# A change to a kernel

A Trainium2 kernel in Tile. Each change is traced through the code before it is run; then its result is given, and at the end why.

## The inputs

From the reference program:

~~~python
D_MODEL = 1024
BATCH = 1
SEQ = 1024
DEPTH = 2
N_A_LAYERS = DEPTH // 2
N_B_LAYERS = DEPTH - N_A_LAYERS
GLA_HEADS = 4
GLA_KEY_DIM = D_MODEL // 2
GLA_VAL_DIM = D_MODEL
GLA_HK = GLA_KEY_DIM // GLA_HEADS
GLA_HV = GLA_VAL_DIM // GLA_HEADS
GLA_GATE_RANK = 16
GLA_GATE_NORM = 16.0
GLA_CHUNK = 64
A_PROJ = 2 * GLA_KEY_DIM + 2 * GLA_VAL_DIM + GLA_GATE_RANK
SWA_HEAD_DIM = 64
SWA_Q_HEADS = D_MODEL // SWA_HEAD_DIM
SWA_GROUP = 8
SWA_KV_HEADS = SWA_Q_HEADS // SWA_GROUP
WINDOW = 128
BLOCK = 128
KV_PROJ = 2 * SWA_KV_HEADS * SWA_HEAD_DIM
REL_BUCKETS = 32
REL_MAX_DIST = 128
D_FF = 4 * D_MODEL
EPS = 1e-6
NEG = -1e30
kernel_name = "yoco_gla_swa_sink_hybrid"
_drawn_inputs = setup_inputs
def setup_inputs(seed: int = 0) -> dict:
    key = jax.random.key(seed)
    ks = jax.random.split(key, 20)
    f32 = jnp.float32
    def w(k, shape, fan_in, scale=1.0):
        return jax.random.normal(k, shape, f32) * (scale * fan_in ** -0.5)
    def gain(k, shape):
        return 1.0 + 0.02 * jax.random.normal(k, shape, f32)
    return {
        "x": jax.random.normal(ks[0], (BATCH, SEQ, D_MODEL), f32),
        "a_w_in": w(ks[1], (N_A_LAYERS, D_MODEL, A_PROJ), D_MODEL),
        "a_w_gk2": w(ks[2], (N_A_LAYERS, GLA_GATE_RANK, GLA_KEY_DIM), GLA_GATE_RANK),
        "a_b_gk": 0.1 * jax.random.normal(ks[3], (N_A_LAYERS, GLA_KEY_DIM), f32),
        "a_onorm": gain(ks[4], (N_A_LAYERS, GLA_HV)),
        "a_w_out": w(ks[5], (N_A_LAYERS, GLA_VAL_DIM, D_MODEL), GLA_VAL_DIM),
        "kv_norm": gain(ks[6], (D_MODEL,)),
        "w_kv": w(ks[7], (D_MODEL, KV_PROJ), D_MODEL),
        "b_w_q": w(ks[8], (N_B_LAYERS, D_MODEL, SWA_Q_HEADS * SWA_HEAD_DIM), D_MODEL),
        "b_sinks": 0.5 * jax.random.normal(ks[9], (N_B_LAYERS, SWA_Q_HEADS), f32),
        "b_w_out": w(ks[10], (N_B_LAYERS, SWA_Q_HEADS * SWA_HEAD_DIM, D_MODEL), D_MODEL),
        "rel_table": 0.5 * jax.random.normal(ks[11], (REL_BUCKETS, SWA_Q_HEADS), f32),
        "ln_mix": gain(ks[12], (DEPTH, D_MODEL)),
        "ln_mlp": gain(ks[13], (DEPTH, D_MODEL)),
        "w_up": w(ks[14], (DEPTH, D_MODEL, D_FF), D_MODEL),
        "w_down": w(ks[15], (DEPTH, D_FF, D_MODEL), D_FF, scale=0.5),
        "ln_final": gain(ks[16], (D_MODEL,)),
    }
def setup_inputs(seed=0):
    import zlib
    import numpy as np
    out = dict(_drawn_inputs(seed))
    spreads = {}
    factors = {'a_onorm': 5.334, 'kv_norm': 8.0, 'b_sinks': 23.581, 'ln_mlp': 3.782, 'ln_final': 8.064}
    for name, (base, spread) in spreads.items():
        noise = np.random.default_rng([zlib.crc32(name.encode()), seed]).standard_normal(out[name].shape)
        drawn = base * np.exp(spread * noise) if base else spread * noise
        out[name] = __import__('jax').numpy.asarray(drawn.astype(out[name].dtype))
    for name, factor in factors.items():
        out[name] = (out[name] * factor).astype(out[name].dtype)
    return out
~~~

## The kernel

This version passes the check below. Parts that the changes do not touch are left out, as marked.

~~~python
import math
from contextlib import ExitStack
import concourse.bass as bass
import concourse.tile as tile
from concourse import mybir
from concourse.masks import make_identity
from concourse._compat import with_exitstack
F32 = mybir.dt.float32
F32R = mybir.dt.float32r
U32 = mybir.dt.uint32
U8 = mybir.dt.uint8
AF = mybir.ActivationFunctionType
ALU = mybir.AluOpType
P = 128
D = 1024
T = 1024
NT = T // P
KD = D // P
HALF = 512
# ... lines 20 to 23 left out
FF = 4096
NF = FF // P
HEADS = 16
HD = 64
# ... lines 28 to 40 left out
def kernel_body(
    ctx: ExitStack,
    tc: tile.TileContext,
    x, a_w_in, a_w_gk2, a_b_gk, a_onorm, a_w_out, kv_norm, w_kv, b_w_q, b_sinks,
    b_w_out, rel_table, ln_mix, ln_mlp, w_up, w_down, ln_final, one_hot, out,
):
    nc = tc.nc
    const = ctx.enter_context(tc.tile_pool(name="const", bufs=1))
    raws = ctx.enter_context(tc.tile_pool(name="raws", bufs=3))
    wts = ctx.enter_context(tc.tile_pool(name="wts", bufs=12))
    acts = ctx.enter_context(tc.tile_pool(name="acts", bufs=36))
    stats = ctx.enter_context(tc.tile_pool(name="stats", bufs=24))
    dram = ctx.enter_context(tc.tile_pool(name="dram", bufs=1, space=bass.MemoryType.DRAM))
    psum = ctx.enter_context(tc.tile_pool(name="psum", bufs=2, space=bass.MemoryType.PSUM))
    def raw_block(shape, name):
        return raws.tile(shape, F32, tag="raw", name=name)
    def wt_block(shape, name):
        return wts.tile(shape, F32R, tag="wt", name=name)
    def act_block(shape, name, dt=F32):
        return acts.tile(shape, dt, tag="act", name=name)
    def stat(name, n=8):
        return stats.tile([P, n], F32, tag="stat", name=name)
    def bank(tag, name, shape=None):
        return psum.tile(shape or [P, HALF], F32, tag=tag, name=name)
# ... lines 65 to 69 left out
    def transpose(*args):
        ins = nc.tensor.transpose(*args)
        if pinned["PE"]:
            tc.keep_in_program_order(ins)
    nc.scalar.preload_act_table_set("natural_log_exp_and_others")
    ident = const.tile([P, P], F32, name="ident")
    make_identity(nc, ident)
    def split(src, shape, name, alloc, lo_eng):
        hi = alloc(shape, f"{name}_hi")
        lo = alloc(shape, f"{name}_lo")
        nc.scalar.copy(hi, src)
        lo_eng.tensor_sub(lo, src, hi.bitcast(F32))
        return hi, lo
    def mm3(ps, lhs, rhs, first, last, **kw):
        matmul(ps, lhsT=lhs[0], rhs=rhs[0], start=first, stop=False, **kw)
        matmul(ps, lhsT=lhs[0], rhs=rhs[1], start=False, stop=False, **kw)
        matmul(ps, lhsT=lhs[1], rhs=rhs[0], start=False, stop=last, **kw)
    def rstd_of(ss, n, name):
        v = stat(f"{name}_v", 1)
        r = stat(f"{name}_r", 1)
# ... lines 90 to 94 left out
        nc.vector.tensor_scalar(t, t, -0.5, 1.5, ALU.mult, ALU.add)
        nc.vector.tensor_mul(r, r, t)
        return r
    def gain_rows(vec, name):
        g = act_block([P, D], name)
        nc.sync.dma_start(g, vec.partition_broadcast(P))
# ... lines 101 to 108 stand in the diff
            return self.part(k, half, 0, HALF)
        def tok(self, k, t):
            return self.part(k, t // 4, (t % 4) * P, (t % 4 + 1) * P)
    def scaled(h, gain, name):
        hs = act_block([P, D], f"{name}_hs")
        ss = stat(f"{name}_ss", 1)
        nc.scalar.activation(hs, h, AF.Square, accum_out=ss)
        r = rstd_of(ss, D, name)
        if gain is None:
            nc.gpsimd.tensor_scalar(hs, h, r, 1.0, ALU.mult, ALU.mult)
        else:
            nc.vector.scalar_tensor_tensor(hs, h, r, gain, ALU.mult, ALU.mult)
        return hs
    def norm_tile(hn, t, h, gain, name):
# ... lines 123 to 128 stand in the diff
                k = q * 4 + j
                transpose(ps[:, j * P:(j + 1) * P], hs[:, k * P:(k + 1) * P], ident)
            pv = ps.rearrange("p (k c) -> p k c", k=4)
            for j in range(2):
                src = pv[:, 2 * j:2 * j + 2, :]
                hi = hn.hi[half][2 * q + j][:, :, c:c + P]
                nc.scalar.copy(hi, src)
                nc.vector.tensor_sub(hn.lo[half][2 * q + j][:, :, c:c + P], src, hi.bitcast(F32))
    def load_cols(w, c0, c1, name):
        raw = raw_block([P, KD, c1 - c0], f"{name}_raw")
        nc.sync.dma_start(raw, w[:, c0:c1].rearrange("(k p) c -> p k c", p=P))
        return raw
    def load_rows(w, k, name):
        raw = raw_block([P, D], f"{name}_raw")
        nc.sync.dma_start(raw, w[k * P:(k + 1) * P, :])
        return raw
    def proj_weights(w, name, k0, k1, in_acts):
        parts = []
        for k in range(k0, k1):
            alloc = (lambda s, nm: act_block(s, nm, F32R)) if k in in_acts else wt_block
            parts.append(split(load_rows(w, k, f"{name}{k}"), [P, D], f"{name}{k}", alloc,
# ... lines 150 to 153 left out
    hn = Normed("hna")
    x_in = {}
    def x_load(t, alloc):
        x_in[t] = alloc([P, D], f"x{t}")
        nc.sync.dma_start(x_in[t], xv[t * P:(t + 1) * P, :])
    x_load(0, act_block)
    g_mix0 = gain_rows(ln_mix[0], "g_mix0")
    x_load(1, act_block)
    def x_norm(t):
        norm_tile(hn, t, x_in[t], g_mix0, "na")
# ... lines 164 to 166 left out
    for t in range(2, 4):
        x_load(t, act_block)
    gla_ctx = ExitStack()
    small = gla_ctx.enter_context(tc.tile_pool(name="gla", bufs=3))
    glr_raw = raw_block([P, KD, 16], "glr_raw")
    nc.sync.dma_start(glr_raw, w_in[:, 3072:3088].rearrange("(k p) c -> p k c", p=P))
    glr_w = small.tile([P, KD, 32], F32R, name="glr_w", bufs=1)
    gk2_raw = raw_block([32, 512], "gk2_raw")
# ... lines 175 to 177 left out
    glrT = act_block([P, T], "glrT", F32R)
# ... lines 179 to 182 left out
    not_first = small.tile([P, HALF], U8, name="not_first", bufs=1)
# ... lines 184 to 190 left out
    for i in range(2):
        a = small.tile([P, P], F32, name=f"attn_sb{i}", bufs=1)
        nc.gpsimd.memset(a, 0.0)
        attn_sb.append(a)
    def glr_part(half, c0, c1):
        ps = bank("x2", f"glr_ps{half}_{c0}")[:32, 0:c1 - c0]
        for k in range(KD):
            hi, lo = hn.part(k, half, c0, c1)
            matmul(ps, lhsT=glr_w[:, k, :], rhs=hi, start=(k == 0), stop=False)
            matmul(ps, lhsT=glr_w[:, k, :], rhs=lo, start=False, stop=(k == KD - 1))
        s = slice(half * HALF + c0, half * HALF + c1)
# ... lines 202 to 206 left out
    class Head:
# ... lines 208 to 212 left out
        def decay(self, half):
            h = self.h
            s = slice(half * HALF, (half + 1) * HALF)
            t1, t2, t3 = (e[:, s] for e in self.e)
# ... lines 217 to 241 left out
    def og_split(t, tags=("x2", "x2")):
        ogT = (act_block([P, KD, P], f"ogTh{t}", F32R), act_block([P, KD, P], f"ogTl{t}", F32R))
        for q in range(2):
# ... lines 245 to 249 left out
            hi = ogT[0][:, q * 4:(q + 1) * 4, :]
# ... lines 251 to 255 left out
    def vg_weights(h):
        parts = []
        for q in range(4):
            raw = raw_block([P, 2, 512], f"wvg{h}_{q}_raw")
            rows = w_in[q * 256:(q + 1) * 256, :]
# ... lines 261 to 280 left out
    hs = {t: scaled(x_in[t], g_mix0, f"na{t}") for t in (2, 3)}
    ps_qk = []
    for half in range(2):
        ps_qk.append([bank("mm", f"q0_{half}"), bank("sc", f"k0_{half}")])
        for i in range(2):
            c0, c1 = i * 256, (i + 1) * 256
# ... lines 287 to 304 left out
    for h in range(GLA_HEADS):
# ... lines 306 to 324 left out
        for e, src in enumerate((qtv[:, :, 0, :], q_odd)):
# ... lines 326 to 345 left out
            sg = small.tile([P, 256], F32, tag="s1", name=f"sg{h}_{n}")
# ... lines 347 to 354 left out
        def inner(n, v, sg):
# ... lines 356 to 363 left out
            ah = small.tile([P, 2, P], F32R, tag="at", name=f"ah{h}_{n}", bufs=1)
            nc.scalar.copy(ah[:, 0], at)
            nc.vector.tensor_sub(ah[:, 1], at, ah[:, 0].bitcast(F32))
            v2 = (v[:, 0], v[:, 1])
            po = bank("x2", f"o{h}_{n}", [P, 256])
            mm3(po, (ah[:, 0], ah[:, 1]), v2, True, n == 0)
            if n > 0:
                ts = slice(n * P, (n + 1) * P)
                mm3(po, (qp[:, ts], ql[:, ts]), state["split"], False, True)
            if n + 1 < NT:
                pst = bank("tp", f"st{h}_{n}", [P, 256])
# ... lines 375 to 382 left out
                nc.scalar.copy(sh[:, 0], s_new)
                nc.vector.tensor_sub(sh[:, 1], s_new, sh[:, 0].bitcast(F32))
                state.update(full=s_new, split=(sh[:, 0], sh[:, 1]))
# ... lines 386 to 391 left out
        kn = [act_block([P, NT, P], f"kn{h}_{i}", F32R) for i in range(2)]
        for q in range(2):
            ps = bank("tp", f"kn{h}_{q}")
            for j in range(4):
                n = q * 4 + j
                transpose(ps[:, j * P:(j + 1) * P], kp[:, n * P:(n + 1) * P], ident)
            ks = slice(q * 4, (q + 1) * 4)
            pv = ps.rearrange("p (k c) -> p k c", k=4)
            nc.scalar.copy(kn[0][:, ks, :], pv)
            nc.vector.tensor_sub(kn[1][:, ks, :], pv, kn[0][:, ks, :].bitcast(F32))
        for n in range(1, NT):
# ... lines 403 to 405 left out
        if h == GLA_HEADS - 1:
            og_first = og_split(0, ("sc", "mm"))
        inner(NT - 1, *prev)
    gla_ctx.close()
    def proj_tile(lhs, wo, h, name, ks):
        ps = [bank(("mm", "sc")[half], f"{name}_{half}") for half in range(2)]
        k0 = ks[0][0]
        for kk in ks:
            for half in range(2):
                s = slice(half * HALF, (half + 1) * HALF)
# ... lines 416 to 418 left out
        for half in range(2):
            s = slice(half * HALF, (half + 1) * HALF)
            nc.vector.tensor_add(h[:, s], h[:, s], ps[half])
    K_ALL = (range(0, 3), range(3, KD))
    class Blocks:
        NAMES = ("b11", "b21", "b22", "t1", "t2", "t3", "t4")
        def __init__(self, name):
            self.name, self.tiles = name, {}
        def alloc(self, op, j):
            self.tiles[op, j] = [act_block([P, 2, HALF], f"{self.name}_{op}{w}{j}", F32R) for w in ("h", "l")]
        def cols(self, op, k):
            return tuple(z[:, k % 2, :] for z in self.tiles[op, k // 2])
        def first_half(self, t, hs):
            if t == 0:
# ... lines 433 to 438 stand in the diff
                for i in range(4):
                    k = q * 4 + i
                    transpose(ps[:, i * P:(i + 1) * P], hs[:, k * P:(k + 1) * P], ident)
                pv = ps.rearrange("p (k c) -> p k c", k=4)
                for j in range(2):
# ... lines 444 to 449 stand in the diff
                for op in ("b22", "t1", "t2", "t3", "t4"):
                    self.alloc(op, j)
# ... lines 452 to 481 stand in the diff
        for t in range(NT):
            if t < len(begun):
                ht = begun[t]
            else:
                ht = act_block([P, D], f"{name}h{t}")
                nc.sync.dma_start(ht, res_of(t))
            lhs = nxt
            if t + 1 < NT:
                nxt = lhs_of(t + 1)
            proj_tile(lhs, wo, ht, f"{name}{t}", K_ALL[1:] if t < len(begun) else K_ALL)
            nc.sync.dma_start(mlp.h_in[t * P:(t + 1) * P, :], ht)
# ... lines 493 to 504 stand in the diff
        PAIRS = NF // 2
        GROUPS = (3, 3, 3, 3, 2, 2)
# ... lines 507 to 525 stand in the diff
            for f in (2 * p, 2 * p + 1):
                r = self.extra([P, KD, P], f"wu{self.layer}_{f}")
# ... lines 528 to 534 stand in the diff
                st["s"] = [raw_block([P, 2, 4, P], f"s{self.layer}_{p}_{i}") for i in range(2)]
                s1, s2, s3, s4 = (z[:, i] for z in st["s"] for i in range(2))
                nc.vector.tensor_add(s1, a21, a22)
                nc.vector.tensor_sub(s2, s1, a11)
                nc.vector.tensor_sub(s3, a11, a21)
                nc.vector.tensor_sub(s4, a12, s2)
            src = {"a11": a11, "a12": a12, "a22": a22}.get(op)
# ... lines 542 to 559 stand in the diff
            self.up_c11(st)
        def up_c1(self, st):
            nc.scalar.copy(st["u"][0][:, 0:HALF], st["x"])
        def up_c11(self, st):
            c11 = st["u"][0][:, 0:HALF]
            nc.vector.tensor_add(c11, c11, st["z"])
        def up(self, p):
            ly = self.layer
            begun = p in self.pairs
# ... lines 569 to 580 stand in the diff
            nc.scalar.copy(u2[:, hi], y)
            self.up_product(x, self.up_op(p, "s2"), "t2", False, False)
            nc.scalar.copy(u1[:, hi], x)
            if not begun:
                st["z"] = bank("x2", f"uz{ly}_{p}")
                self.up_product(st["z"], self.up_op(p, "a12"), "b21", True, True)
                self.up_c11(st)
            self.up_product(x, self.up_op(p, "s3"), "t3", False, False)
            nc.vector.tensor_add(u2[:, hi], u2[:, hi], x)
            self.up_product(y, self.up_op(p, "s4"), "b22", False, True)
            nc.vector.tensor_add(u1[:, hi], u1[:, hi], y)
            self.up_product(x, self.up_op(p, "a22"), "t4", False, True)
# ... lines 593 to 646 stand in the diff
                a, b = pr.ops(prod, alloc)
                mm3(ps, (a[:, 0, s], a[:, 1, s]), (b[:, 0, :], b[:, 1, :]), first and i == 0,
                    i == len(pairs) - 1, skip_group_check=not (first and last))
        def gather(self, j, row, col, ps):
            h = self.hres[row * 4 + j][:, col * HALF:(col + 1) * HALF]
            nc.vector.tensor_add(h, h, ps)
# ... lines 653 to 662 stand in the diff
                pairs = [self.Pair(self, p) for p in range(p0, p0 + n)]
                p0 += n
                if p0 < self.PAIRS:
                    x = [bank(("mm", "sc")[j // 2], f"dx{ly}_{g}_{j}") for j in range(4)]
                    order = (("p1", x, True, (0, 0)), ("p2", z, g == 0, None), ("p6", x, False, (0, 1)),
# ... lines 668 to 680 stand in the diff
                            if to:
                                self.gather(j, *to, b)
                    continue
                before_last()
# ... lines 685 to 711 stand in the diff
        nc.sync.dma_start(oh, one_hot)
        rel = act_block([BUCKETS, HEADS], "rel")
        nc.sync.dma_start(rel, rel_table)
        ps = bank("x2", "band_ps")
        matmul(ps[:HEADS, 0:P], lhsT=rel, rhs=oh, start=True, stop=True)
# ... lines 717 to 724 stand in the diff
    gq = const.tile([P, KD, 1], F32, name="gq")
    nc.sync.dma_start(gq, ln_mix[1].rearrange("(k p o) -> p k o", p=P, o=1), allow_slow_non_contiguous=True)
    gkv = const.tile([P, KD, 1], F32, name="gkv")
# ... lines 728 to 737 stand in the diff
            mm3(ps, (w[0][:, k, :], w[1][:, k, :]), hn.cols(k, half), k == 0, k == KD - 1)
# ... lines 739 to 746 stand in the diff
        kv["v_st"] = [wt_block([P, NT, P], f"v_st{g}") for g in range(2)]
        kv["vT"] = act_block([P, T], "vT")
    def k_proj(half):
        s = slice(half * HALF, (half + 1) * HALF)
        ps = proj_T(kv["wk"], half, "mm", f"kT{half}")
        for g in range(2):
            src = ps[g * HD:(g + 1) * HD, :]
            hi, lo = kv["k_hi"][g], kv["k_lo"][g]
            for r in range(2):
                nc.scalar.copy(hi[r * HD:(r + 1) * HD, s], src)
            for r in range(2):
                nc.vector.tensor_sub(lo[r * HD:(r + 1) * HD, s], src, hi[g * HD:(g + 1) * HD, s].bitcast(F32))
    def v_proj(half):
        ps = proj_T(kv["wv"], half, "mm", f"vT{half}")
        nc.scalar.copy(kv["vT"][:, half * HALF:(half + 1) * HALF], ps)
    def v_turn(half):
        pt = bank("tp", f"vt{half}")
        for j in range(4):
            n = half * 4 + j
            transpose(pt[:, j * P:(j + 1) * P], kv["vT"][:, n * P:(n + 1) * P], ident)
        pv = pt.rearrange("p (k c) -> p k c", k=4)
        for g in range(2):
            v = kv["v_st"][g][:, half * 4:(half + 1) * 4, :]
            nc.scalar.copy(v[:, :, 0:HD], pv[:, :, g * HD:(g + 1) * HD])
            nc.vector.tensor_sub(v[:, :, HD:P], pv[:, :, g * HD:(g + 1) * HD], v[:, :, 0:HD].bitcast(F32))
    build_bias()
    hs_c = {}
# ... lines 774 to 783 stand in the diff
    turn_tile(hn, 5, hs_c[5], "nc")
# ... lines 785 to 794 stand in the diff
    def q_alloc(t):
        return [act_block([P, T], f"qs{t}_{i}", F32R) for i in range(2)]
    def q_mm(ps, w, half, ks, pin=False):
        for k in ks:
            pinned["PE"] = pin and k == ks[0]
            mm3(ps, (w[0][:, k, :], w[1][:, k, :]), hn.cols(k, half), k == 0, k == KD - 1)
        pinned["PE"] = False
    def q_out(ps, st, half):
        s = slice(half * HALF, (half + 1) * HALF)
        for i in range(2):
            own = slice(i * HD, (i + 1) * HD)
            oth = slice((1 - i) * HD, (2 - i) * HD)
            nc.scalar.copy(st[i][own, s], ps[own, :])
            nc.vector.tensor_sub(st[i][oth, s], ps[own, :], st[i][own, s].bitcast(F32))
    neg_sinks = const.tile([P, HEADS, 1], F32, name="neg_sinks")
    nc.vector.tensor_scalar(neg_sinks, sinks, -1.0, None, ALU.mult)
    UNIT = 2
    STEPS = NT * NT
# ... lines 813 to 816 left out
    def score(s, st, bias):
        t, n = divmod(s, NT)
        g = t // 4
        if s % UNIT == 0:
            u = s // UNIT
            units[u] = {"s": act_block([P, UNIT, 2, 2 * P], f"s{u}")}
            for nm in ("mx", "sm", "nm", "es"):
                units[u][nm] = stat(f"{nm}{u}", 2 * UNIT).rearrange("p (j i) -> p j i", i=2)
        un, j = unit_of(s)
        c0 = P if n == 0 else 0
        ps = bank("sc", f"sc{s}", [P, 2, 2 * P])
        keys = slice((n - 1) * P + c0, (n + 1) * P)
        for i in range(2):
            q = st[i][:, n * P:(n + 1) * P]
            matmul(ps[:, i, c0:], lhsT=q, rhs=kv["k_hi"][g][:, keys], start=True, stop=False)
            matmul(ps[:, i, c0:], lhsT=q, rhs=kv["k_lo"][g][:, keys], start=False, stop=True)
            nc.vector.tensor_tensor_reduce(
                out=un["s"][:, j, i, c0:], in0=ps[:, i, c0:], in1=bias[:, i, c0:], scale=HD ** -0.5,
                scalar=NEG, op0=ALU.add, op1=ALU.max, accum_out=un["mx"][:, j, i:i + 1])
        if j == UNIT - 1:
            ns = neg_sinks[:, 2 * t:2 * t + 2, :].rearrange("p i o -> p o i").broadcast_to([P, UNIT, 2])
            nc.vector.scalar_tensor_tensor(un["nm"], un["mx"], -1.0, ns, ALU.mult, ALU.min)
            nc.vector.tensor_sub(un["es"], un["nm"], ns)
            nc.scalar.activation(un["es"], un["es"], AF.Exp)
    def soft(s):
        un, j = unit_of(s)
        c0 = P if s % NT == 0 else 0
        for i in range(2):
            row = un["s"][:, j, i, c0:]
            nc.scalar.activation(row, row, AF.Exp, bias=un["nm"][:, j, i:i + 1], accum_out=un["sm"][:, j, i:i + 1])
# ... lines 847 to 849 left out
    def weigh(s):
        un, j = unit_of(s)
        c0 = P if s % NT == 0 else 0
        for i in range(2):
            row = un["s"][:, j, i, c0:]
            nc.gpsimd.tensor_scalar(row, row, un["sm"][:, j, i:i + 1], 1.0, ALU.mult, ALU.mult)
    def turn(s):
        un, j = unit_of(s)
        nk = 1 if s % NT == 0 else 2
        pt = bank("tp", f"pt{s}", [P, 2, 2, P])
        for c in range(nk):
            for i in range(2):
                col = P - c * P
                transpose(pt[:, c, i, :], un["s"][:, j, i, col:col + P], ident)
        pT = wt_block([P, 2, 2, 2 * P], f"pT{s}")
        src = pt[:, 0:nk].rearrange("p c i q -> p c (i q)")
        nc.scalar.copy(pT[:, 0, 0:nk], src)
        nc.vector.tensor_sub(pT[:, 1, 0:nk], src, pT[:, 0, 0:nk].bitcast(F32))
        p_tiles[s] = pT
    def value(s):
        t, n = divmod(s, NT)
# ... lines 871 to 873 left out
        po = bank("x2", f"av{s}", [P, 2 * P])
        for c in range(nk):
            for w in range(2):
                matmul(po, lhsT=kv["v_st"][g][:, n - c, :], rhs=pT[:, w, c, :],
                                 start=(c == 0 and w == 0), stop=(c == nk - 1 and w == 1))
        tmp = small.tile([HD, 2 * P], F32, tag="s1", name=f"avl{s}")
        nc.scalar.copy(tmp, po[HD:P, :])
        for i in range(2):
            nc.vector.tensor_add(oT[n][i * HD:(i + 1) * HD, t, :], po[0:HD, i * P:(i + 1) * P], tmp[:, i * P:(i + 1) * P])
    qw = {0: q_weights(0)}
    q_cur = q_alloc(0)
    for half in range(2):
        ps = bank("mm", f"qT0_{half}")
        q_mm(ps, qw[0], half, range(KD))
# ... lines 888 to 894 left out
    bias = None
# ... lines 896 to 900 left out
    def begin_out(t, k):
        if k == 0:
            ht = act_block([P, D], f"boh{t}")
            nc.sync.dma_start(ht, h_d[t * P:(t + 1) * P, :])
            begun.append(ht)
            hl = wt_block([P, 2, 3, P], f"oTa{t}")
            nc.scalar.copy(hl[:, 0], oT[t][:, 0:3, :])
            nc.gpsimd.tensor_sub(hl[:, 1], oT[t][:, 0:3, :], hl[:, 0].bitcast(F32))
            ahead[t] = hl, [bank("mm", f"boa{t}_{half}") for half in range(2)]
        hl, ps = ahead[t]
        for half in range(2):
            s = slice(half * HALF, (half + 1) * HALF)
# ... lines 913 to 915 left out
            if k == 2:
                nc.vector.tensor_add(begun[t][:, s], begun[t][:, s], ps[half])
    L_SOFT, L_WEIGH, L_TURN, L_VALUE = 2, 4, 5, 6
    for s in range(STEPS + L_VALUE):
        if s < STEPS:
# ... lines 921 to 927 stand in the diff
                k = len(wo)
                wo += proj_weights(b_w_out[0], "bwo", k, k + 1, ())
            if n == W_AT and t + 2 < NT:
                qw[t + 2] = q_weights(t + 2)
            score(s, q_cur, bias)
# ... lines 933 to 938 left out
        if s < STEPS and t + 1 < NT:
            half, q = divmod(n, 4)
            if q == 0:
                q_ps = bank("mm", f"qT{t + 1}_{half}")
# ... lines 943 to 945 left out
        f = s - (STEPS - NT)
# ... lines 947 to 950 left out
        if s < STEPS and n == NT - 1:
            q_cur = q_nxt
    swa_ctx.close()
    wo += proj_weights(b_w_out[0], "bwo", len(wo), KD, (6, 7))
    g_mlp1 = gain_rows(ln_mlp[1], "g_mlp1")
    mlp1 = Mlp(1)
    def o_split(t):
        k0 = 3 if t < AHEAD else 0
        return split(oT[t][:, k0:, :], [P, KD - k0, P], f"oTs{t}", lambda s, nm: act_block(s, nm, F32R), nc.gpsimd)
    mix_out(o_split(0), o_split, wo, lambda t: h_d[t * P:(t + 1) * P, :], g_mlp1, "bo", mlp1, begun)
    g_fin = []
    halves = [slice(0, HALF), slice(HALF, D)]
    def finish1(t):
        h = mlp1.hres[t]
        y = act_block([P, D], f"y{t}")
        ss = stat(f"fin{t}_ss", 2)
        for i, s in enumerate(halves):
            nc.scalar.activation(y[:, s], h[:, s], AF.Square, accum_out=ss[:, i:i + 1])
        for i, s in enumerate(halves):
            nc.vector.tensor_mul(y[:, s], h[:, s], g_fin[0][:, s])
        tot = stat(f"fin{t}_tot", 1)
        nc.vector.tensor_add(tot, ss[:, 0:1], ss[:, 1:2])
        r = rstd_of(tot, D, f"fin{t}")
        nc.vector.tensor_scalar(y[:, halves[0]], y[:, halves[0]], r, None, ALU.mult)
        nc.scalar.activation(y[:, halves[1]], y[:, halves[1]], AF.Copy, scale=r)
# ... lines 976 to 981 stand in the diff
def kernel(**inputs):
    import numpy as _np
    import concourse.bacc as _bacc
    import concourse.tile as _tile
    from concourse import mybir as _mybir
# ... lines 987 to 989 left out
    for name in _INS + ["one_hot"]:
        a = bucket_one_hot() if name == "one_hot" else _np.ascontiguousarray(inputs[name])
        arrays[f"in_{name}_dram"] = a
        args.append(nc.dram_tensor(f"in_{name}_dram", a.shape, _mybir.dt.from_np(a.dtype), kind="ExternalInput").ap())
    for i, (shape, dtype) in enumerate(_OUTS):
        dt = _mybir.dt.from_np(_np.dtype(dtype))
        args.append(nc.dram_tensor(f"out_{i}_dram", shape, dt, kind="ExternalOutput").ap())
# ... lines 997 to 1001 left out
~~~

## The check

Each version is built for the chip and then run in the instruction-level simulator with its race detector on. The run must end, and the outputs must be finite and agree with the reference within bounds. A version can fail by a data race, a semaphore race, a deadlock, NaN or inf, wrong values, a read of memory that it has not written, or a refusal by the build. The simulator fills memory that was never written with NaN and refuses most reads of bytes that still belong to an earlier tile. Tile gives a tile its slot at its first write; tiles of one tag take their slots in the order in which the code first writes them, while other ready work may be reordered; a deadlock over slots is found when the kernel is built.

## Change 1, to the kernel above

~~~diff
--- before.py
+++ after.py
@@ -101,8 +101,11 @@
         return g
     class Normed:
         def __init__(self, name):
-            self.hi, self.lo = ([[act_block([P, 2, HALF], f"{name}_{w}{i}_{j}", F32R) for j in range(KD // 2)]
-                                 for i in range(2)] for w in ("hi", "lo"))
+            self.name, self.hi, self.lo = name, {}, {}
+        def alloc(self, half):
+            if half not in self.hi:
+                for w, z in (("hi", self.hi), ("lo", self.lo)):
+                    z[half] = [act_block([P, 2, HALF], f"{self.name}_{w}{half}_{j}", F32R) for j in range(KD // 2)]
         def part(self, k, half, c0, c1):
             return tuple(z[half][k // 2][:, k % 2, c0:c1] for z in (self.hi, self.lo))
         def cols(self, k, half):
@@ -123,6 +126,7 @@
         turn_tile(hn, t, scaled(h, gain, f"{name}{t}"), name)
     def turn_tile(hn, t, hs, name):
         half, c = t // 4, (t % 4) * P
+        hn.alloc(half)
         for q in range(2):
             ps = bank("tp", f"{name}{t}_tp{q}")
             for j in range(4):
@@ -433,6 +437,7 @@
                 for op in ("b11", "b21"):
                     for j in range(2):
                         self.alloc(op, j)
+                self.raw = [act_block([P, 2, HALF], f"{self.name}_r{j}") for j in range(2)]
             s = slice(t * P, (t + 1) * P)
             for q, op in enumerate(("b11", "b21")):
                 ps = bank("tp", f"{self.name}{t}_tp{q}")
@@ -444,6 +449,8 @@
                     hi, lo = self.tiles[op, j]
                     src = pv[:, 2 * j:2 * j + 2, :]
                     nc.scalar.copy(hi[:, :, s], src)
+                    if q == 0:
+                        nc.scalar.copy(self.raw[j][:, :, s], src)
                     nc.vector.tensor_sub(lo[:, :, s], src, hi[:, :, s].bitcast(F32))
         def second_half(self, i, j, hs):
             if i == 0:
@@ -452,30 +459,36 @@
             c = slice(i * 256, (i + 1) * 256)
             pq = []
             for q in range(2):
-                ps = bank("tp", f"{self.name}b{i}{j}_tp{q}", [P, 2, 2, P])
+                ps = bank(("tp", "sc")[q], f"{self.name}b{i}{j}_tp{q}", [P, 2, 2, P])
                 for a in range(2):
                     k = 4 * q + 2 * j + a
                     for t in range(2):
-                        transpose(ps[:, a, t, :], hs[2 * i + t][:, k * P:(k + 1) * P], ident)
+                        transpose(ps[:, a, t, :], hs[4 + 2 * i + t][:, k * P:(k + 1) * P], ident)
                 pq.append(ps.rearrange("p a t c -> p a (t c)"))
-            p12, p22 = pq
-            hi, lo = ([self.tiles[op, j][w][:, :, c] for op in self.NAMES] for w in range(2))
-            h11, l11, h21, l21 = (z.bitcast(F32) for z in (hi[0], lo[0], hi[1], lo[1]))
-            ta = raw_block([P, 2, 2, 256], f"{self.name}ta{i}{j}")
-            tb = raw_block([P, 2, 2, 256], f"{self.name}tb{i}{j}")
-            t1, t2, t3, t4 = ta[:, 0], ta[:, 1], tb[:, 0], tb[:, 1]
-            nc.vector.tensor_sub(t1, p12, h11)
-            nc.scalar.copy(t3, p12)
-            nc.scalar.copy(hi[2], p22)
-            nc.vector.tensor_sub(t1, t1, l11)
-            nc.vector.tensor_sub(t2, p22, t1)
-            nc.vector.tensor_sub(t3, p22, t3)
-            nc.vector.tensor_sub(lo[2], p22, hi[2].bitcast(F32))
-            nc.gpsimd.tensor_sub(t4, h21, t2)
-            nc.gpsimd.tensor_add(t4, t4, l21)
-            for n, z in enumerate((t1, t2, t3, t4)):
-                nc.scalar.copy(hi[3 + n], z)
-                (nc.vector if n == 3 else nc.gpsimd).tensor_sub(lo[3 + n], z, hi[3 + n].bitcast(F32))
+            p1, p2 = pq
+            (_, h21, h22, h1, h2, h3, h4), (_, l21, l22, l1, l2, l3, l4) = (
+                [self.tiles[op, j][w][:, :, c] for op in self.NAMES] for w in range(2))
+            r11 = self.raw[j][:, :, c]
+            tmp = raw_block([P, 2, 2, 256], f"{self.name}ta{i}{j}")
+            b12, t1 = tmp[:, 0], tmp[:, 1]
+            v = nc.vector
+            nc.scalar.copy(b12, p1)
+            nc.scalar.copy(h22, p2)
+            v.tensor_sub(p1, p1, r11)
+            v.tensor_sub(l22, p2, h22.bitcast(F32))
+            v.tensor_sub(p2, p2, b12)
+            nc.scalar.copy(h3, p2)
+            nc.scalar.copy(t1, p1)
+            nc.scalar.copy(h1, p1)
+            v.tensor_sub(l3, p2, h3.bitcast(F32))
+            v.tensor_add(p2, p2, r11)
+            nc.gpsimd.tensor_sub(l1, t1, h1.bitcast(F32))
+            nc.scalar.copy(h2, p2)
+            v.tensor_sub(l2, p2, h2.bitcast(F32))
+            v.tensor_sub(p2, h21.bitcast(F32), p2)
+            v.tensor_add(p2, p2, l21.bitcast(F32))
+            nc.scalar.copy(h4, p2)
+            v.tensor_sub(l4, p2, h4.bitcast(F32))
     def mix_out(first, lhs_of, wo, res_of, gain, name, mlp, begun=()):
         nxt = first
         hs = {}
@@ -493,12 +506,13 @@
             hs[t] = scaled(ht, gain, f"{name}n{t}")
             if 0 < t <= NT // 2:
                 mlp.blocks.first_half(t - 1, hs.pop(t - 1))
-        hs = [hs[t] for t in range(NT // 2, NT)]
-        mlp.up_begin(0)
-        mlp.blocks.second_half(0, 0, hs)
+            if t == 6:
+                mlp.blocks.second_half(0, 0, hs)
+        mlp.up_begin(0, "mm")
         mlp.blocks.second_half(1, 0, hs)
-        mlp.up_begin(1)
+        mlp.up_begin(1, "mm")
         mlp.blocks.second_half(0, 1, hs)
+        mlp.up_begin(2, "x2")
         mlp.blocks.second_half(1, 1, hs)
     wo += proj_weights(a_w_out[0], "wo", 3, KD, (KD - 1,))
     class Mlp:
@@ -507,19 +521,18 @@
         def __init__(self, layer):
             self.layer = layer
             self.h_in = dram.tile([T, D], F32, name=f"hm{layer}")
-            self.u = dram.tile([FF, T], F32, name=f"u{layer}")
+            self.u_ops = dram.tile([self.PAIRS, 3, P, 2, HALF], F32, name=f"uo{layer}")
+            self.u_sums = dram.tile([self.PAIRS, 2, P, 2, HALF], F32, name=f"us{layer}")
             self.blocks = Blocks(f"hb{layer}")
             self.pairs = {}
             self.ctx = ExitStack()
             self.more = self.ctx.enter_context(tc.tile_pool(name=f"mlp{layer}", bufs=4, reuse_waits="tile"))
-        def extra(self, shape, name):
-            return self.more.tile(shape, F32, tag="more", name=name)
-        def lo_engine(self):
-            return nc.gpsimd
-        def op_split(self, src, shape, name, alloc, lo_eng):
+        def extra(self, shape, name, dt=F32):
+            return self.more.tile(shape, dt, tag="more", name=name)
+        def op_split(self, src, shape, name, alloc):
             op = alloc([P, 2] + shape, name)
             nc.scalar.copy(op[:, 0], src)
-            lo_eng.tensor_sub(op[:, 1], src, op[:, 0].bitcast(F32))
+            nc.vector.tensor_sub(op[:, 1], src, op[:, 0].bitcast(F32))
             return op
         def up_load(self, p):
             raw = []
@@ -528,7 +541,7 @@
                 nc.sync.dma_start(r, w_up[self.layer][:, f * P:(f + 1) * P].rearrange("(k p) c -> p k c", p=P))
                 raw.append(r)
             return raw
-        def up_op(self, p, op, alloc=None):
+        def up_op(self, p, op):
             st = self.pairs[p]
             (a11, a12), (a21, a22) = ((r[:, 0:4, :], r[:, 4:8, :]) for r in st["raw"])
             if op == "s1":
@@ -542,18 +555,17 @@
             if src is None:
                 n = int(op[1]) - 1
                 src = st["s"][n // 2][:, n % 2]
-            return self.op_split(src, [4, P], f"{op}_{self.layer}_{p}", alloc or wt_block, nc.gpsimd)
+            return self.op_split(src, [4, P], f"{op}_{self.layer}_{p}", wt_block)
         def up_product(self, ps, a, op, first, last):
             for k in range(4):
                 mm3(ps, (a[:, 0, k, :], a[:, 1, k, :]), self.blocks.cols(op, k), first and k == 0, k == 3,
                     skip_group_check=not (first and last))
-        def up_begin(self, p):
+        def up_begin(self, p, tag):
             ly = self.layer
             st = self.pairs[p] = {"raw": self.up_load(p)}
-            alloc = lambda s, nm: act_block(s, nm, F32R)
-            ops = [self.up_op(p, op, alloc) for op in ("a11", "a12")]
-            st["x"], st["z"] = bank("mm", f"ux{ly}_{p}"), bank("x2", f"uz{ly}_{p}")
-            st["u"] = [act_block([P, T], f"u{ly}_{p}_{i}") for i in range(2)]
+            ops = [self.up_op(p, op) for op in ("a11", "a12")]
+            st["x"], st["z"] = bank(tag, f"ux{ly}_{p}"), bank("x2", f"uz{ly}_{p}")
+            st["u"] = [act_block([P, T], f"u{ly}_{p}_0")]
             self.up_product(st["x"], ops[0], "b11", True, False)
             self.up_c1(st)
             self.up_product(st["z"], ops[1], "b21", True, True)
@@ -569,12 +581,13 @@
             if not begun:
                 st = self.pairs[p] = {"raw": self.up_load(p)}
                 a11 = self.up_op(p, "a11")
-                st["u"] = [act_block([P, T], f"u{ly}_{p}_{i}") for i in range(2)]
+                st["u"] = [act_block([P, T], f"u{ly}_{p}_0")]
                 st["x"] = bank("mm", f"ux{ly}_{p}")
                 self.up_product(st["x"], a11, "b11", True, False)
                 self.up_c1(st)
             st = self.pairs[p]
             lo, hi = slice(0, HALF), slice(HALF, T)
+            st["u"].append(act_block([P, T], f"u{ly}_{p}_1"))
             u1, u2 = st["u"]
             x, y = st["x"], bank("sc", f"uy{ly}_{p}")
             self.up_product(y, self.up_op(p, "s1"), "t1", True, False)
@@ -593,54 +606,62 @@
             nc.scalar.activation(u2[:, lo], x, AF.Relu)
             nc.vector.tensor_scalar(u2[:, hi], u2[:, hi], 0.0, None, ALU.max)
             nc.vector.tensor_scalar(u1, u1, 0.0, None, ALU.max)
-            for i, u in enumerate((u1, u2)):
+            for u in (u1, u2):
                 nc.scalar.activation(u, u, AF.Square)
-                f = 2 * p + i
-                nc.sync.dma_start(self.u[f * P:(f + 1) * P, :], u)
+            a11, a21, a12, a22 = (u[:, z] for u in (u1, u2) for z in (lo, hi))
+            for i, src in enumerate((a11, a12, a22)):
+                op = self.op_split(src, [HALF], f"uo{ly}_{p}_{i}", lambda s, nm: act_block(s, nm, F32R))
+                nc.sync.dma_start(self.u_ops[p, i], op.bitcast(F32))
+            sums = [act_block([P, 2, HALF], f"us{ly}_{p}_{i}") for i in range(2)]
+            s1, s2, s3, s4 = (z[:, i] for z in sums for i in range(2))
+            nc.vector.tensor_add(s1, a21, a22)
+            nc.vector.tensor_sub(s2, s1, a11)
+            nc.sync.dma_start(self.u_sums[p, 0], sums[0])
+            nc.vector.tensor_sub(s3, a11, a21)
+            nc.vector.tensor_sub(s4, a12, s2)
+            nc.sync.dma_start(self.u_sums[p, 1], sums[1])
             del self.pairs[p]
         PRODUCTS = {"p1": ("a11", "b11"), "p2": ("a12", "b21"), "p3": ("s4", "b22"), "p4": ("a22", "t4"),
                     "p5": ("s1", "t1"), "p6": ("s2", "t2"), "p7": ("s3", "t3")}
         class Pair:
             def __init__(self, mlp, p):
-                ly = mlp.layer
-                self.mlp, self.p, self.made = mlp, p, {}
-                self.n = 0
-                lo, hi = slice(0, HALF), slice(HALF, T)
-                u, w = [], []
-                for f in (2 * p, 2 * p + 1):
-                    r = act_block([P, T], f"du{ly}_{f}")
-                    nc.sync.dma_start(r, mlp.u[f * P:(f + 1) * P, :])
-                    u.append(r)
-                for f in (2 * p, 2 * p + 1):
-                    r = act_block([P, D], f"dw{ly}_{f}")
-                    nc.sync.dma_start(r, w_down[ly][f * P:(f + 1) * P, :])
-                    w.append(r)
-                self.src = {"a11": u[0][:, lo], "a21": u[0][:, hi], "a12": u[1][:, lo], "a22": u[1][:, hi],
-                            "b11": w[0][:, lo], "b12": w[0][:, hi], "b21": w[1][:, lo], "b22": w[1][:, hi]}
+                self.mlp, self.p, self.src, self.made = mlp, p, {}, {}
+            def sums_of_u(self, i):
+                r = act_block([P, 2, HALF], f"ds{self.mlp.layer}_{self.p}_{i}")
+                nc.sync.dma_start(r, self.mlp.u_sums[self.p, i])
+                for k in range(2):
+                    self.src[f"s{2 * i + k + 1}"] = r[:, k]
+            def rows(self, i):
+                ly, f = self.mlp.layer, 2 * self.p + i
+                r = act_block([P, D], f"dw{ly}_{f}")
+                nc.sync.dma_start(r, w_down[ly][f * P:(f + 1) * P, :])
+                self.src[f"b{i + 1}1"], self.src[f"b{i + 1}2"] = r[:, 0:HALF], r[:, HALF:D]
             def sums(self):
-                z, ly, p = self.src, self.mlp.layer, self.p
-                s = raw_block([P, 2, HALF], f"ds{ly}_{p}")
-                t = self.mlp.extra([P, 2, HALF], f"dt{ly}_{p}")
-                z["s1"], z["s2"], z["t1"], z["t2"] = s[:, 0], s[:, 1], t[:, 0], t[:, 1]
-                z["s3"], z["s4"], z["t3"], z["t4"] = z["a21"], z["a12"], z["b12"], z["b21"]
+                z = self.src
+                t = self.mlp.extra([P, 2, HALF], f"dt{self.mlp.layer}_{self.p}")
+                z["t1"], z["t2"], z["t3"], z["t4"] = t[:, 0], t[:, 1], z["b12"], z["b21"]
                 v = nc.vector
-                v.tensor_add(z["s1"], z["a21"], z["a22"])
                 v.tensor_sub(z["t1"], z["b12"], z["b11"])
-                v.tensor_sub(z["s2"], z["s1"], z["a11"])
                 v.tensor_sub(z["t2"], z["b22"], z["t1"])
-                v.tensor_sub(z["s3"], z["a11"], z["a21"])
                 v.tensor_sub(z["t3"], z["b22"], z["b12"])
-                v.tensor_sub(z["s4"], z["a12"], z["s2"])
                 v.tensor_sub(z["t4"], z["b21"], z["t2"])
+            def op(self, op, alloc):
+                if op not in self.made:
+                    name = f"d{op}_{self.mlp.layer}_{self.p}"
+                    if op[0] == "a":
+                        self.made[op] = r = act_block([P, 2, HALF], name, F32R)
+                        nc.sync.dma_start(r.bitcast(F32), self.mlp.u_ops[self.p, ("a11", "a12", "a22").index(op)])
+                    else:
+                        if op in ("b11", "b21"):
+                            self.rows(int(op[1]) - 1)
+                        elif op[0] == "s" and op not in self.src:
+                            self.sums_of_u((int(op[1]) - 1) // 2)
+                        elif op == "t2":
+                            self.sums()
+                        self.made[op] = self.mlp.op_split(self.src[op], [HALF], name, alloc)
+                return self.made[op]
             def ops(self, prod, alloc):
-                if prod not in self.made:
-                    out = []
-                    for op in self.mlp.PRODUCTS[prod]:
-                        self.n += 1
-                        eng = nc.vector if self.n % 7 == 0 else nc.gpsimd
-                        out.append(self.mlp.op_split(self.src[op], [HALF], f"d{op}_{self.mlp.layer}_{self.p}", alloc, eng))
-                    self.made[prod] = out
-                return self.made[prod]
+                return [self.op(op, alloc) for op in self.mlp.PRODUCTS[prod]]
         def down_product(self, ps, pairs, prod, j, alloc, first, last):
             s = slice(j * P, (j + 1) * P)
             for i, pr in enumerate(pairs):
@@ -653,10 +674,6 @@
         def down(self, finish, before_last):
             ly = self.layer
             self.hres = []
-            for t in range(NT):
-                h = act_block([P, D], f"hr{ly}_{t}")
-                nc.sync.dma_start(h, self.h_in[t * P:(t + 1) * P, :])
-                self.hres.append(h)
             z = [bank(("tp", "x2")[j // 2], f"dz{ly}_{j}") for j in range(4)]
             p0 = 0
             for g, n in enumerate(self.GROUPS):
@@ -668,13 +685,15 @@
                              ("p7", x, False, (1, 1)), ("p4", x, False, (1, 0)), ("p5", None, True, (1, 1)),
                              ("p3", None, False, (0, 1)))
                     for prod, banks, first, to in order:
-                        if prod == "p6":
-                            for pr in pairs:
-                                pr.sums()
                         if prod == "p5":
                             x = [bank(("mm", "sc")[j // 2], f"dy{ly}_{g}_{j}") for j in range(4)]
                         for pr in pairs:
                             pr.ops(prod, wt_block)
+                        if g == 0 and prod in ("p1", "p2"):
+                            for t in range(len(self.hres), len(self.hres) + 4):
+                                h = act_block([P, D], f"hr{ly}_{t}")
+                                nc.sync.dma_start(h, self.h_in[t * P:(t + 1) * P, :])
+                                self.hres.append(h)
                         for j in range(4):
                             b = (banks or x)[j]
                             self.down_product(b, pairs, prod, j, wt_block, first, prod in ("p4", "p3"))
@@ -685,27 +704,23 @@
                 made = [0]
                 def alloc(s, nm):
                     made[0] += 1
-                    return wt_block(s, nm) if made[0] <= 12 else act_block(s, nm, F32R)
+                    return wt_block(s, nm) if made[0] <= 10 else act_block(s, nm, F32R)
                 for j in range(4):
                     x = bank("mm", f"ex{ly}_{j}")
                     y = bank("sc", f"ey{ly}_{j}")
                     for prod, b, first, to in (("p1", x, True, (0, 0)), ("p2", z[j], False, (0, 0)),
-                                               ("p5", y, True, (1, 1)), ("p6", x, False, (0, 1)), ("p3", y, False, (0, 1)),
+                                               ("p6", x, False, (0, 1)), ("p5", y, True, (1, 1)), ("p3", y, False, (0, 1)),
                                                ("p7", x, False, (1, 1)), ("p4", x, False, (1, 0))):
-                        if prod == "p5" and j == 0:
-                            for pr in pairs:
-                                pr.sums()
                         self.down_product(b, pairs, prod, j, alloc, first, prod in ("p2", "p4", "p3"))
                         self.gather(j, *to, b)
                         if prod == "p3":
                             finish(j)
                     finish(4 + j)
-            self.ctx.close()
         def run(self, finish, before_last):
             for p in range(self.PAIRS):
                 self.up(p)
             self.down(finish, before_last)
-    bias_d = dram.tile([HEADS, P, 2 * P], F32, name="bias_d")
+    band_d = dram.tile([HEADS, P, 3 * P], F32, name="band_d")
     h_d = dram.tile([T, D], F32, name="h_d")
     def build_bias():
         oh = act_block([BUCKETS, P], "oh")
@@ -717,8 +732,8 @@
         band = act_block([HEADS, 3 * P], "band")
         nc.vector.memset(band, 8.0 * NEG)
         nc.vector.tensor_scalar(band[:, P:2 * P], ps[:HEADS, 0:P], 8.0, None, ALU.mult)
-        for i in range(P):
-            nc.sync.dma_start(bias_d[:, i, :], band[:, P - 1 - i:3 * P - 1 - i])
+        for r in range(0, P, 32):
+            nc.sync.dma_start(band_d[:, r:r + 32, :], band.rearrange("h (o m) -> h o m", o=1).broadcast_to([HEADS, 32, 3 * P]))
     g_mlp0 = gain_rows(ln_mlp[0], "g_mlp0")
     mlp = Mlp(0)
     mix_out(og_first, og_split, wo, lambda t: xv[t * P:(t + 1) * P, :], g_mlp0, "op", mlp)
@@ -728,10 +743,10 @@
     nc.sync.dma_start(gkv, kv_norm.rearrange("(k p o) -> p k o", p=P, o=1), allow_slow_non_contiguous=True)
     sinks = const.tile([P, HEADS, 1], F32, name="sinks")
     nc.sync.dma_start(sinks, b_sinks[0].rearrange("(h o) -> h o", o=1).partition_broadcast(P))
-    def gained(w, c0, c1, g, name):
+    def gained(w, c0, c1, g, name, alloc=wt_block):
         raw = load_cols(w, c0, c1, name)
         nc.vector.tensor_mul(raw, raw, g.broadcast_to([P, KD, c1 - c0]))
-        return split(raw, [P, KD, c1 - c0], name, wt_block, nc.gpsimd)
+        return split(raw, [P, KD, c1 - c0], name, alloc, nc.gpsimd)
     def proj_T(w, half, tag, name):
         ps = bank(tag, name)
         for k in range(KD):
@@ -739,8 +754,9 @@
         return ps
     kv = {}
     def kv_weights():
-        kv["wk"] = gained(w_kv, 0, P, gkv, "wkk")
-        kv["wv"] = gained(w_kv, P, 2 * P, gkv, "wkv")
+        for i, w in enumerate(("wk", "wv")):
+            kv[w] = gained(w_kv, i * P, (i + 1) * P, gkv, f"kv{w}",
+                           (lambda s, nm: mlp.extra(s, nm, F32R)) if i == 0 else wt_block)
     def kv_tiles():
         kv["k_hi"] = [wt_block([P, T], f"k_hi{g}") for g in range(2)]
         kv["k_lo"] = [wt_block([P, T], f"k_lo{g}") for g in range(2)]
@@ -774,10 +790,12 @@
     def finish0(t):
         nc.sync.dma_start(h_d[t * P:(t + 1) * P, :], mlp.hres[t])
         hs_c[t] = scaled(mlp.hres[t], None, f"nc{t}")
+        if 2 < t < 4:
+            for i in range(t):
+                turn_tile(hn, i, hs_c[i], "nc")
+    hn = Normed("hnc")
     mlp.run(finish0, kv_weights)
-    hn = Normed("hnc")
-    for t in range(NT // 2):
-        turn_tile(hn, t, hs_c[t], "nc")
+    turn_tile(hn, 3, hs_c[3], "nc")
     kv_tiles()
     k_proj(0)
     turn_tile(hn, 4, hs_c[4], "nc")
@@ -785,10 +803,11 @@
     v_proj(0)
     turn_tile(hn, 6, hs_c[6], "nc")
     turn_tile(hn, 7, hs_c[7], "nc")
+    k_proj(1)
+    v_proj(1)
+    mlp.ctx.close()
     swa_ctx = ExitStack()
     small = swa_ctx.enter_context(tc.tile_pool(name="swa", bufs=4, reuse_waits="tile"))
-    k_proj(1)
-    v_proj(1)
     oT = [act_block([P, KD, P], f"oT{t}") for t in range(NT)]
     def q_weights(t):
         return gained(b_w_q[0], t * P, (t + 1) * P, gq, f"wbq{t}")
@@ -921,7 +940,9 @@
             t, n = divmod(s, NT)
             if n == 0:
                 bias = small.tile([P, 2, 2 * P], F32, tag="bias", name=f"bias{t}", bufs=2)
-                nc.sync.dma_start(bias, bias_d[2 * t:2 * t + 2].rearrange("h i j -> i h j"))
+                rows = bass.AP(tensor=band_d.tensor, offset=band_d.offset + 2 * t * 3 * P * P + P - 1,
+                               ap=[[3 * P - 1, P], [3 * P * P, 2], [1, 2 * P]])
+                nc.sync.dma_start(bias, rows)
                 if t + 1 < NT:
                     q_nxt = q_alloc(t + 1)
             if s >= STEPS - 14 and n in (2, 4) or s == STEPS - 6:
@@ -976,6 +997,7 @@
         for s in halves:
             nc.sync.dma_start(out[0, t * P:(t + 1) * P, s], y[:, s])
     mlp1.run(finish1, lambda: g_fin.append(gain_rows(ln_final, "g_fin")))
+    mlp1.ctx.close()
 _INS = ["x", "a_w_in", "a_w_gk2", "a_b_gk", "a_onorm", "a_w_out", "kv_norm", "w_kv", "b_w_q", "b_sinks",
         "b_w_out", "rel_table", "ln_mix", "ln_mlp", "w_up", "w_down", "ln_final"]
 _OUTS = [((1, 1024, 1024), "float32")]
~~~

### Trace

1. The hunks, in order.
   - `Normed`: its sixteen `act` tiles are now made per half by `alloc(half)`, called in `turn_tile`.
   - `Blocks.first_half`: two new `act` tiles `self.raw` hold an unsplit copy of b11.
   - `second_half`: its banks come from `tp` and `sc`; sums are formed in place in PSUM; `hs` is indexed by 4..7.
   - `mix_out`: `second_half(0, 0, hs)` moves to t == 6; three `up_begin` calls replace two, with tags `mm`, `mm`, `x2`.
   - `Mlp.__init__`, `up_op`, `up_begin`: DRAM `u_ops` and `u_sums` replace `u`; the begun operands move from `act` to `wt`; only one `u` tile is made early.
   - `up`: makes the second `u` tile, then splits and stores operands and sums.
   - `Pair`, `down`: operands load on demand, `hres` loads four at a time, and the last group's p5/p6 order changes.
   - `build_bias` and the bias load: `band_d` and a hand-built AP.
   - `kv_weights`, `hn`, `ctx.close()`: `wk` goes to `extra`, the new `Normed` is made earlier, the pool closes later.

2. `second_half` arithmetic. Is a value overwritten too soon? With p1 = b12 and p2 = b22, `tensor_sub(p1, p1, r11)` gives t1 = b12 - b11, after `b12` was copied out. `tensor_sub(p2, p2, b12)` gives t3, and `l22` was taken before it. `tensor_add(p2, p2, r11)` gives t2 = b22 - b12 + b11, which equals b22 - t1. The next two updates of p2 give b21 - t2 = t4. Each `h`/`l` pair is taken between updates.

   Legality: each Vector line has one PSUM input at most, and the PSUM writes are 4-byte, which the Trainium skill's PSUM page requires. The GpSimd line uses `l1`, `t1` and `h1`, all SBUF. This place closes.

3. Indices of `hs`. `first_half` pops 0..3 at t = 1..4. At t == 6 the dict holds 4, 5, 6, and `second_half(0, 0)` reads `hs[4 + 2 * i + t]`, that is 4 and 5. i = 1 reads 6 and 7 after the loop. `raw[j][:, :, c]` has columns 0..511 written by t = 0..3 before then. Closed.

4. `act` slots after the loop. b11 and b21 hold 8, raw 2, the five j = 0 operands 10, `hs` 4: 24. The u of pairs 0 and 1 make 26, and j = 1 adds 10: exactly 36. The u of pair 2 would be the 37th; `hs[4]` and `hs[5]` have their last read in `second_half(0, 1)`, so two slots come free. On count alone it fits.

5. The `more` pool. `bufs=4, reuse_waits="tile"`, and `up_load` makes one tile in tag `more` per f in `(2 * p, 2 * p + 1)`, two per pair.
   - `up_begin(0, "mm")`: slots 1 and 2.
   - `up_begin(1, "mm")`: slots 3 and 4.
   - `up_begin(2, "x2")`: a fifth and a sixth tile.

   So pair 2's first DMA must wait until pair 0's raw tiles are released. When is that? `up_begin(0)` reads only a11 and a12. `up(0)` reads the same raw tiles again: `self.up_op(p, "s1")` runs `tensor_add(s1, a21, a22)` and the following sums; `up_op(p, "a12")` is skipped when begun; `self.up_op(p, "a22")` for "t4" splits straight from `st["raw"]`. The last reader of pair 0's raw tiles is therefore that a22 split in `up(0)`. All of `up` stands after `mix_out` in the code.

6. Can `up(0)` run ahead while pair 2 waits? Other ready work may be reordered, so the question is whether `up(0)` is ready without pair 2. Its operands come from `wt_block`: s1, s2, s3, s4, a22 are `wt` tiles. The code writes pair 2's a11 and a12, also `wt` tiles now (`ops = [self.up_op(p, op) for op in ("a11", "a12")]`), before any of them. Tiles of one tag are first written in code order. Thus:
   - pair 0's a22 `wt` tile is first written after pair 2's a11 `wt` tile;
   - pair 2's a11 split reads pair 2's raw tile;
   - that raw tile's first write needs a slot of `more`;
   - the slot is held by pair 0's raw tile until pair 0's a22 split has read it.

   The chain closes on itself. The number of `wt` slots, twelve, does not break it, because order and not space makes the link.

7. Is there a second way out, through the other tag? `st["u"].append(act_block([P, T], f"u{ly}_{p}_1"))` in `up(0)` is an `act` tile first written after pair 2's `u{ly}_2_0`, whose first write is `up_c1`, a copy of pair 2's product, again behind pair 2's load. So pair 0's second `u` tile also stands behind pair 2 in the `act` order. Pair 1 offers no slot either: its raw tiles are last read in `up(1)`, later still.

   Did the earlier form have this? It began pairs 0 and 1 only, four tiles in four slots, and pair 2 loaded in `up(2)`, after both were done. The pool's size is not altered by the diff.

8. PSUM at the same place. `up_begin(2)` takes two `x2` banks, x and z. z of pairs 0 and 1 is released by `up_c11` at the end of each begin, so two banks are available. No further cycle here.

9. `band_d`. Partition i starts at P - 1 + i * (3P - 1), which is row i, column 127 - i; the last reads columns 0..255 of row 127, within 384. This equals the old `band[:, P - 1 - i:3 * P - 1 - i]`. Values hold.

10. p1 makes a11 and `rows(0)`; p2 makes a12 and `rows(1)`; p6 makes s2 by `sums_of_u(0)` and t2 by `sums()`, after b11 and b21 were split. p5 then finds s1 and t1; in the last group p6 now also precedes p5. p7 loads sums 1 for s3 and s4; in the last group p3, which precedes it, does. `hres` 0..3 exist before p1's gather into row 0, and 4..7 before p7's into row 1. Nothing is read unwritten.

11. Pool closing. `mlp.ctx.close()` now follows `v_proj(1)` and precedes the `swa` pool, so the stack order of pools holds, and `wk` in `more` stays valid through `k_proj(1)`.

12. Weighing. Steps 2 to 4 and 8 to 11 close. Steps 5 to 7 leave a cycle over slots that depends on no timing: six `more` tiles are begun over four slots, and the releasing reads sit behind pair 2 in the `wt` order. The build's slot check should meet it in layer 0, before anything is simulated. The forecast is a deadlock.

Verdict before the run: it deadlocks (chance of passing: 8 in 100).

### Result

The version passed the check. It also gave the right result on a Trainium2 chip.

## Why change 1 passed

A near version deadlocked:

~~~text
DeadlockException: Deadlock detected!
Tile wbq3_raw_10173 (needed by I-10174, InstDMACopy from kernel.py::143) is waiting for a slot of tag 'raw' of pool 'raws' (bufs=3); all of that tag's slots are held by wbq0_raw_9777, wbq1_raw_9862, wbq2_raw_9908.
Tile dt0_14_9107 (needed by I-9108, InstTensorTensor from kernel.py::644) is waiting for a slot of tag 'more' of pool 'mlp0' (bufs=4); all of that tag's slots are held by kvwk_hi_9047, kvwk_lo_9048, kvwv_hi_9054, kvwv_lo_9055.
Tile ex0_2_9320 (needed by I-9322, InstMatmult from kernel.py::67) is waiting for a slot of tag 'mm' of pool 'psum' (bufs=2); all of that tag's slots are held by ex0_0_9058, ex0_1_9241.
[cut]
~~~

From that version to this one:

~~~diff
--- before.py
+++ after.py
@@ -705,5 +705,5 @@
                 def alloc(s, nm):
                     made[0] += 1
-                    return wt_block(s, nm) if made[0] <= 12 else act_block(s, nm, F32R)
+                    return wt_block(s, nm) if made[0] <= 10 else act_block(s, nm, F32R)
                 for j in range(4):
                     x = bank("mm", f"ex{ly}_{j}")
@@ -721,5 +721,5 @@
                 self.up(p)
             self.down(finish, before_last)
-    band_d = dram.tile([HEADS, 3 * P], F32, name="band_d")
+    band_d = dram.tile([HEADS, P, 3 * P], F32, name="band_d")
     h_d = dram.tile([T, D], F32, name="h_d")
     def build_bias():
@@ -733,5 +733,6 @@
         nc.vector.memset(band, 8.0 * NEG)
         nc.vector.tensor_scalar(band[:, P:2 * P], ps[:HEADS, 0:P], 8.0, None, ALU.mult)
-        nc.sync.dma_start(band_d, band)
+        for r in range(0, P, 32):
+            nc.sync.dma_start(band_d[:, r:r + 32, :], band.rearrange("h (o m) -> h o m", o=1).broadcast_to([HEADS, 32, 3 * P]))
     g_mlp0 = gain_rows(ln_mlp[0], "g_mlp0")
     mlp = Mlp(0)
@@ -755,5 +756,6 @@
     def kv_weights():
         for i, w in enumerate(("wk", "wv")):
-            kv[w] = gained(w_kv, i * P, (i + 1) * P, gkv, f"kv{w}", lambda s, nm: mlp.extra(s, nm, F32R))
+            kv[w] = gained(w_kv, i * P, (i + 1) * P, gkv, f"kv{w}",
+                           (lambda s, nm: mlp.extra(s, nm, F32R)) if i == 0 else wt_block)
     def kv_tiles():
         kv["k_hi"] = [wt_block([P, T], f"k_hi{g}") for g in range(2)]
@@ -939,6 +941,6 @@
             if n == 0:
                 bias = small.tile([P, 2, 2 * P], F32, tag="bias", name=f"bias{t}", bufs=2)
-                rows = bass.AP(tensor=band_d.tensor, offset=band_d.offset + 2 * t * 3 * P + P - 1,
-                               ap=[[-1, P], [3 * P, 2], [1, 2 * P]])
+                rows = bass.AP(tensor=band_d.tensor, offset=band_d.offset + 2 * t * 3 * P * P + P - 1,
+                               ap=[[3 * P - 1, P], [3 * P * P, 2], [1, 2 * P]])
                 nc.sync.dma_start(bias, rows)
                 if t + 1 < NT:
~~~

The tightest place is the last group of `down`. `before_last()` runs `kv_weights` first, and its tiles live until `k_proj` and `v_proj`, which need `hn` and so the finished `hres`.

In the near version both weights used `mlp.extra`: hi and lo of two weights, four tiles in tag `more` (bufs=4). The message shows them, `kvwk_hi_9047` to `kvwv_lo_9055`, with `dt0_14_9107` waiting. That tile holds t1 and t2, and t4 is formed from t2, so the products, `finish0`, `hn` and the release of the kv tiles all wait on it. `ex0_2_9320` and `wbq3_raw_10173` are likely queued behind this.

`(lambda s, nm: mlp.extra(s, nm, F32R)) if i == 0 else wt_block` leaves `more` with two wk tiles. Two slots remain for `dt` of pairs 14 and 15, both held from p6 until the t1 split at p5; t3 and t4 are written over b12 and b21 in the `dw` tiles.

wv now takes two of the twelve `wt` slots. `made[0] <= 10` keeps 10 + 2 = 12, and the other 12 of the 22 split operands go to `act`. A limit of 12 with this wv is not run.

The rule on held slots comes from the message. The passing run shows that these counts fit.

The trace in hindsight. Steps 5 to 7 went wrong. Their counts stand: three begun pairs, six `more` tiles, four slots. The near version's differing lines leave those begins alone, yet its message shows all four slots held by kv tiles made much later, so pair 2's loads did get slots.

Step 5 took the two raw tiles of a pair as one. By `((r[:, 0:4, :], r[:, 4:8, :]) for r in st["raw"])` the first tile holds a11 and a12 and the second a21 and a22, so the a22 split in `up(0)` is the last reader of the second tile only. Pair 0's first tile is last read by the sums in `up_op(p, "s1")`. Those write `raw` tiles, which stand behind no `wt` or `act` tile of pair 2, so they can run while pair 2 waits and free one slot of `more`. Pair 2's a11 and a12 need only its own first tile, so that one slot lets them go on. The `wt` link of step 6 and the `act` link of step 7 then clear with the order of first writes kept, and the cycle of step 12 does not exist.

Step 11 visited wk only for pool order. It never counted `more` and `wt` across `before_last()`, where `kv_weights`, `self.mlp.extra([P, 2, HALF]` and the limit of 10 show the real squeeze. The trace named no second fault; the arithmetic, AP and load-order checks in steps 2, 9 and 10 recount correctly.

To carry over. When weights for a later phase are put into a tag that the current phase still uses, count the tiles held until that phase against those the current one must still make, in every tag they were moved to. Before a cycle over slots is called, find the last reader of each held tile separately, since one freed slot may open it.
